# A change to a kernel

A Trainium2 kernel in Tile. Each change is traced through the code before it is run; then its result is given, and at the end why.

## The inputs

From the reference program:

~~~python
D_MODEL = 1024
BATCH = 1
SEQ = 256
DEPTH = 2
PLE_DIM = 256
N_EVEN = (DEPTH + 1) // 2
N_ODD = DEPTH // 2
DA_HEADS = 4
DA_HEAD_DIM = 64
DA_V_DIM = 2 * DA_HEAD_DIM
DA_QK_WIDTH = DA_HEADS * 2 * DA_HEAD_DIM
DA_WIDTH = DA_HEADS * DA_V_DIM
ROPE_THETA = 500000.0
ROT_DIM = DA_HEAD_DIM // 4
Q_BLOCK = 128
SC_WIDTH = 512
SC_WIDTH_CONV = 3
EVEN_IN_WIDTH = 3 * DA_QK_WIDTH // 2 * 2 // 2 * 0 + DA_QK_WIDTH * 2 + DA_WIDTH + 3 * SC_WIDTH
GM_WIDTH = D_MODEL
GM_GROUPS = 8
GM_GROUP_CH = GM_WIDTH // GM_GROUPS
GM_CHUNK = 128
D_FF = 2816
N_EXPERTS = 8
TOP_K = 2
MOE_BLOCK = 256
RMS_EPS = 1e-6
LN_EPS = 1e-5
HEAD_DIM = 64
D_MIX = D_MODEL
N_MIXERS = 4
N_GROUP_HEADS = D_MIX // (N_MIXERS * HEAD_DIM)
QB = 128
NEG = -1e30
TINY = 1e-30
BIG = 1e9
SWA_HEADS = N_GROUP_HEADS
SWA_KV_HEADS = 2
SWA_WINDOW = 128
MLA_HEADS = N_GROUP_HEADS
MLA_Q_RANK = 3 * D_MODEL // 16
MLA_KV_RANK = D_MODEL // 8
MLA_NOPE = 64
MLA_ROPE = 32
MLA_V = 64
ROPE_THETA_2 = 10000.0
NSA_CMP_LEN = 32
def setup_inputs(seed=0):
    out = dict(first_inputs(seed))
    for name, value in second_inputs(seed + 1).items():
        if name != "x":
            out[name + "_2"] = value
    return out
def setup_inputs(seed=0):
    import zlib
    import numpy as np
    out = dict(_drawn_inputs(seed))
    spreads = {}
    factors = {'ln_ple': 3.44,
     'c_ln_b': 4.944,
     'norm_mix_g_2': 8.0,
     'norm_mlp_g_2': 4.542,
     'b_ada_2': 2.674,
     'swa_sinks_2': 28.112,
     'mla_q_norm_g_2': 8.0,
     'mla_kv_norm_g_2': 8.0,
     'nsa_cmp_pos_k_2': 8.0,
     'nsa_cmp_pos_v_2': 31.15,
     'nsa_cmp_k_w1_2': 4.334,
     'nsa_cmp_k_w2_2': 4.198,
     'final_norm_g_2': 8.293}
    for name, (base, spread) in spreads.items():
        noise = np.random.default_rng([zlib.crc32(name.encode()), seed]).standard_normal(out[name].shape)
        drawn = base * np.exp(spread * noise) if base else spread * noise
        out[name] = jnp.asarray(drawn.astype(out[name].dtype))
    for name, factor in factors.items():
        out[name] = (out[name] * factor).astype(out[name].dtype)
    return out
~~~

## The kernel

This version passes the check below. Parts that the changes do not touch are left out, as marked.

~~~python
import contextlib
import math
import concourse.bass as bass
import concourse.tile as tile
from concourse import mybir
F32 = mybir.dt.float32
F32R = mybir.dt.float32r
BF = mybir.dt.bfloat16
I32 = mybir.dt.int32
U32 = mybir.dt.uint32
AF = mybir.ActivationFunctionType
OP = mybir.AluOpType
AX = mybir.AxisListType
PSUM = bass.MemoryType.PSUM
T = 256
D = 1024
KD = 8
DFF = 2816
NE = 8
NL = 4
# ... lines 21 to 26 left out
def _flat(ap):
    n = len(ap.shape)
# ... lines 29 to 33 left out
def experts():
    ch = []
    for f in range(6):
        for nm, w in (("m1", "moe_w1"), ("m3", "moe_w3")):
            if f < 5:
                for h in range(2):
                    ch.append(((nm, f, h), [128, 4, 512], w, 512 * h, 512, 512 * f, 512))
            else:
                ch.append(((nm, f, 0), [128, 8, 256], w, 0, D, 512 * f, 256))
        for h in range(2 if f < 5 else 1):
# ... lines 44 to 50 stand in the diff
    if f < 2:
        return [(nm, e, 2 * f + n, h) for h in range(2) for n in range(2)]
    return [(nm, e, 4, 0), (nm, e, 5, 0), (nm, e, 4, 1)]
def down_keys(e, f):
    if e < NL:
        return [("m2", e, f, h) for h in range(2 if f < 5 else 1)]
    return [("m2", e, 2 * f + n, h) for n in range(2) for h in range(2 if 2 * f + n < 5 else 1)]
def stream():
    ch = []
    def pack(key, nm, i, parts):
        ch.append((key, [128, KD, sum(n for _, n in parts)], [(nm, i, 0, D, c, n) for c, n in parts]))
    def cols(key, nm, i, c0, n=256):
        pack(key, nm, i, [(c0, n)])
    def rows(key, nm, i, r0, n=256):
        ch.append((key, [128, n // 128, D], [(nm, i, r0, n, 0, D)]))
# ... lines 66 to 86 left out
    for n in range(len(steps) + 1):
        keys = up_keys("m1", *steps[n]) + up_keys("m3", *steps[n]) if n < len(steps) else []
        keys += down_keys(*steps[n - 1]) if n else []
# ... lines 90 to 93 left out
    for l in range(2):
        for n, parts in enumerate((
# ... lines 96 to 98 left out
            pack((f"c{n}", l), "w_in_2", (l,), parts)
# ... lines 100 to 107 left out
def lay_out(inputs):
    import numpy as np
    ch = [c for c in stream() if c[2]]
    out = np.empty(sum(128 * s[1] * s[2] for _, s, _ in ch), np.float32)
    o = 0
    for _, shape, blocks in ch:
        n = 128 * shape[1] * shape[2]
        to = out[o:o + n].reshape(2, 128, shape[1] // 2, shape[2])
        c = 0
        for nm, i, r0, nr, c0, nc in blocks:
            w = inputs[nm][i][r0:r0 + nr, c0:c0 + nc]
            to[..., c:c + nc] = w.reshape(2, shape[1] // 2, 128, nc).transpose(0, 2, 1, 3)
# ... lines 120 to 122 left out
def lay_out_experts(inputs):
# ... lines 124 to 126 left out
    for n, (_, shape, nm, r0, nr, c0, nc) in enumerate(ch):
        w = inputs[nm][0, :, r0:r0 + nr, c0:c0 + nc].reshape(NE, 2, shape[1] // 2, 128, nc)
        out[:, 2 * n:2 * n + 2] = w.transpose(0, 1, 3, 2, 4).reshape(NE, 2, 128, 1024)
    return out
class Halves:
    def __init__(self, t):
        self.t, self.h = t, t[0].shape[1]
        self.shape = [128, self.h * len(t), t[0].shape[2]]
# ... lines 135 to 137 left out
class Prog:
    def __init__(self, tc, a, st, look=2, raw=3, dbg=None):
        self.tc, self.nc, self.a, self.st = tc, tc.nc, a, st
        self.dbg = dbg or {}
        self.look, self.nraw = look, raw
# ... lines 143 to 145 left out
    def pool(self, name, bufs=1, **k):
        return self.st.enter_context(self.tc.tile_pool(name=name, bufs=bufs, **k))
    def big(self, name, shape, dt=F32):
        return self.p8.tile(shape, dt, tag="B8", name=name)
    def psum(self, tag, name, shape=(128, 512), dt=F32):
        if tag not in self.banks:
            tag = "ac"
        pool = self.pm if tag in ("mm", "st") else self.pp
        return pool.tile(list(shape), dt, tag=tag, name=name, bufs=self.banks[tag])
    def mm(self, name, shape=(128, 512), dt=F32):
        return self.psum("mm", name, shape, dt)
    def ac(self, name, shape=(128, 512), dt=F32):
        return self.psum("ac", name, shape, dt)
# ... lines 159 to 167 left out
    def add(self, gen, follows=False):
        self.bgq.append((gen, follows))
# ... lines 170 to 178 left out
    def bg(self, n=1):
        for _ in range(n):
# ... lines 181 to 185 left out
            if self.bgq and len(self.active) < self.cap:
                g = self.bgq.pop(0)[0]
                try:
                    next(g)
                    self.active.append(g)
# ... lines 191 to 195 left out
    def plan(self):
        self.ch = stream()
        off = 0
        self.at = []
        for _, shape, blocks in self.ch:
            self.at.append(off)
            if blocks:
                off += 128 * shape[1] * shape[2]
        self.at_key = {c[0]: n for n, c in enumerate(self.ch)}
        self.at_expert = {c[0]: n for n, c in enumerate(experts())}
        self.i_load = self.i_split = self.i_get = 0
# ... lines 207 to 216 stand in the diff
        return self.ch[i][2] is None and self.ch[i][0][1] >= NL
    def packed(self, i, h):
        key, shape, blocks = self.ch[i]
        if blocks is None:
            n, src = 2 * self.at_expert[key[:1] + key[2:]] + h, self.a["moe"]
# ... lines 222 to 224 left out
        n = shape[1] * shape[2] // 2
        src = self.a["stream"]
        return bass.AP(tensor=src.tensor, offset=src.offset + self.at[i] + 128 * n * h, ap=[[n, 128], [1, n]])
    def _load(self):
        i = self.i_load
        _, shape, _ = self.ch[i]
        n = shape[1] // 2
        if self.extra:
            r = [x.rearrange("p (k n) -> p k n", k=n) for x in self.extra.pop(0)]
        else:
            home = next((x for x in self.homes if x["free"] and x["ok"](i)), None)
            if home is None:
                return False
            home["free"] -= 1
# ... lines 239 to 245 stand in the diff
        self.i_load += 1
        return True
    def leave(self, i):
        if i in self.at_home:
            self.at_home.pop(i)["free"] += 1
    def half(self, raw):
        nc = self.nc
        hi = self.p_hi.tile(raw.shape, F32R, tag="hi", name="hi")
        lo = self.p_lo.tile(raw.shape, F32R, tag="lo", name="lo")
        with self.after(*self.hold):
            nc.scalar.activation(hi, raw, AF.Copy)
            nc.vector.tensor_sub(lo, raw, hi.bitcast(F32))
        return hi, lo
    def _split(self, first=()):
        i = self.i_split
        raws = self.raws.pop(i)
        if self.plain(i):
            self.parts[i] = Halves(raws)
        else:
            hl = list(first) + [self.half(r) for r in raws[len(first):]]
            self.parts[i] = tuple(Halves([x[n] for x in hl]) for n in range(2))
            self.leave(i)
        self.i_split += 1
    def fill(self):
# ... lines 270 to 279 stand in the diff
            self._split()
            self.fill()
    def get(self, key):
        i = self.i_get
        assert self.ch[i][0] == key, (self.ch[i][0], key)
        self.fill()
        while self.i_split <= i:
            self._split()
            self.fill()
        self.i_get += 1
        if self.plain(i):
            self.got.append(i)
        return self.parts.pop(i)
# ... lines 293 to 295 left out
    def hilo(self, hi, lo, src):
        self.nc.scalar.activation(hi, src, AF.Copy)
        self.nc.vector.tensor_sub(lo, src, hi.bitcast(F32))
    def rsqrt(self, out, ss, inv_n, eps):
        nc = self.nc
        t = self.p_s.tile(list(ss.shape), F32, tag="rq1", name="rqt", bufs=1)
        ms = self.p_s.tile(list(ss.shape), F32, tag="rq2", name="rqm", bufs=1)
# ... lines 303 to 305 left out
    def newton(self, out, t, ms):
        nc = self.nc
        y = self.p_s.tile(list(ms.shape), F32, tag="rq4", name="rqy", bufs=1)
# ... lines 309 to 312 left out
    def mmT(self, ps, w, x, j, nk=KD, start=True, m=128):
# ... lines 314 to 322 left out
    def mmX(self, ps, x, w, tb, c0=0, nc_=256):
# ... lines 324 to 328 left out
        for k in range(KD):
            for p, q in ((xhi, whi), (xhi, wlo), (xlo, whi)):
                nc.tensor.matmul(ps, p[:, k, t], q[:, k, c0:c0 + nc_], start=n == 0, stop=n == 3 * KD - 1,
                                 skip_group_check=True)
                n += 1
    def xt(self, name, n=T):
        return self.p_x.tile([128, KD, n], F32R, tag="X", name=name)
    def out_pair(self, i, h):
# ... lines 337 to 339 left out
        ps = self.ac("oTp", (128, 2, 2, 128))
# ... lines 341 to 344 left out
        self.final.append(ps)
# ... lines 346 to 349 left out
        for b in range(2):
            for n, ps in enumerate(self.final):
# ... lines 352 to 359 left out
    def begin_x(self, g=None, sh=None, g2=None):
# ... lines 361 to 364 left out
        hi, lo = self.xt("xhi", n), self.xt("xlo", n)
        if sh is not None:
            self.nc.gpsimd.memset(hi[:, :, T + 1:].bitcast(F32), 0.0)
            self.nc.gpsimd.memset(lo[:, :, T + 1:].bitcast(F32), 0.0)
            self.hilo(hi[:, :, T], lo[:, :, T], sh)
        if g2 is not None:
            gg = self.p_s.tile([128, KD], F32, tag="gg", name="gg", bufs=1)
            self.nc.vector.tensor_mul(gg, g, g2)
            g = gg
        self.nx = (hi, lo, g, g2)
# ... lines 375 to 380 left out
    def prep_x(self, i, h):
        nc = self.nc
        hi, lo, g, _ = self.nx
        for j in range(2):
            k = 2 * i + j
            last = (nc.scalar.activation(hi[:, k, 0:T], h[:, j], AF.Identity, scale=g[:, k:k + 1]),
# ... lines 387 to 418 left out
    def get_r(self):
        nc = self.nc
        ssq = self.psum("st", "ssq", (128, 2, 2))
        for n, sq in enumerate(self.sqs):
# ... lines 423 to 443 left out
    def spread(self, rc):
        nc = self.nc
        dg = self.p_s.tile([128, 2, 128], F32, tag="diag", name="diag")
        ps = self.psum("st", "rsp", (128, T))
# ... lines 448 to 452 left out
        if self.nx[0].shape[2] > T:
# ... lines 454 to 457 left out
    def finish(self, i, ps, gate=None):
# ... lines 459 to 467 left out
    def outproj(self, keys, x, nxt, gate=None):
        for i in range(4):
# ... lines 470 to 472 left out
            ps = self.mm("op", (128, 2, T))
# ... lines 474 to 479 left out
    def ffn(self, nf, up, dkey, nxt, gate=None):
        acc = [self.ac(f"y{i}", (128, 2, T)) for i in range(4)]
        G = {}
        def down(f):
# ... lines 484 to 489 left out
            for dt in range(KD):
# ... lines 491 to 509 left out
        ghi = self.p_ph.tile([128, 2, T], F32R, tag="ghi", name="ghi", bufs=2)
        glo = self.p_ph.tile([128, 2, T], F32R, tag="glo", name="glo", bufs=2)
        return ghi, glo
    def setup(self):
        nc, a = self.nc, self.a
        self.p_c = self.pool("const")
# ... lines 516 to 524 stand in the diff
    def setup2(self):
        nc, a, c = self.nc, self.a, self.p_c
        self.hT = c.tile([128, KD, T], F32, name="hT")
        for i in range(4):
            nc.sync.dma_start(self.hT[:, 2 * i:2 * i + 2], a["xT"][:, 2 * i:2 * i + 2])
        self.sv = c.tile([128, 224], F32, name="sv_sb")
        nc.scalar.dma_start(self.sv, a["vec"])
        self.svo = dict(VEC)
# ... lines 533 to 549 left out
        for i in range(4):
            last = self.prep_x(i, self.hT[:, 2 * i:2 * i + 2])
            if i == 2:
                with self.after(*last):
                    h = self.half(self.raws[0][0])
# ... lines 555 to 559 left out
        self.first = last
# ... lines 561 to 598 left out
    def rope_tables(self, pos, freqs, nm):
# ... lines 600 to 602 left out
        for i, f in enumerate(freqs):
# ... lines 604 to 628 left out
    def rope(self, t1, t2, cos, sin, shape, pool, nm):
        nc = self.nc
        u = [pool.tile(list(shape), F32, tag=f"{nm}{i}", name=f"{nm}{i}") for i in range(4)]
# ... lines 632 to 637 left out
    def ple_proj(self, l):
        nc, a = self.nc, self.a
        pt, hi, lo = self.pt
# ... lines 641 to 649 left out
    def ple(self, l, nxt):
# ... lines 651 to 657 left out
        for i in range(4):
# ... lines 659 to 666 left out
            sg = self.p_ph.tile([128, 2, T], F32, tag="sg", name="sg", bufs=2)
# ... lines 668 to 698 left out
        ps = self.psum("st", "adaps", (128, 6, 8))
# ... lines 700 to 704 left out
        for _ in range(n):
# ... lines 706 to 808 left out
        ps = self.ac("onT", (128, 2, T))
# ... lines 810 to 835 left out
    def softmax(self, s, ps, op, dist, scale, nm, sm, sink=None):
# ... lines 837 to 848 left out
        ps = self.psum("pT", "pTp", (128, 384))
# ... lines 850 to 852 left out
    def da_head(self, h, qp, kT, v, oA):
        nc, p = self.nc, self.p_ph
        S = []
# ... lines 856 to 875 left out
        ps = self.ptrans(E[0], "w")
# ... lines 877 to 902 left out
    def gm_mixer(self):
# ... lines 904 to 906 left out
        v = self.big("gv", [128, 2, 1024])
        u = self.big("gu", [128, KD, T])
        xhi, xlo = self.xt("ghi8"), self.xt("glo8")
        sums = p.tile([128, 2, 4], F32, name="lns")
        for i in range(4):
            w = self.get(("cin", 4 + i))
            ps = self.mm("cv", (128, 2, 256))
# ... lines 914 to 922 left out
        def ln():
            mu = p.tile([128, 2], F32, name="lnmu")
            nc.vector.tensor_reduce(mu, sums, axis=AX.X, op=OP.add)
# ... lines 926 to 940 left out
        for i in range(4):
            w = self.get(("cin", i))
            ps = self.mm("cu", (128, 2, T))
# ... lines 944 to 949 left out
        for i in range(4):
            ps = self.ac("vs", (128, 2, 2, 128))
# ... lines 952 to 963 left out
    def moe(self, nxt):
        nc, a = self.nc, self.a
        p = self.p_ph
        rw = p.tile([128, 512], F32, tag="mg", name="rw", bufs=2)[:, :KD * NE].rearrange("p (k e) -> p k e", e=NE)
        nc.scalar.dma_start(rw, a["router_w"][0].rearrange("(k p) e -> p k e", p=128))
        rwh = p.tile([128, KD, NE], F32R, name="rwh")
        rwl = p.tile([128, KD, NE], F32R, name="rwl")
# ... lines 971 to 981 left out
        xtk = [self.xt(f"xtk{q}").rearrange("p (s b k) t -> p s b (k t)", s=2, b=2) for q in range(2)]
        def rows(s, b, q, f):
            ps = self.ac("xtp", (128, 512), F32R)
            for j in range(4):
                nc.tensor.transpose(ps[:, 128 * j:128 * j + 128], x[s][:, 4 * q + j, 128 * b:128 * b + 128],
                                    self.identr)
            return f(xtk[q][:, s, b], ps.bitcast(F32))
        def act(out, ps):
            return nc.scalar.activation(out, ps, AF.Copy)
        for s in range(2):
# ... lines 992 to 1000 stand in the diff
        self.mmT(lg, (rwh, rwl), x, 0, m=NE)
        lgs = p.tile([128, 512], F32, tag="mg", name="lgs", bufs=2)[:NE, :T]
        nc.vector.tensor_copy(lgs, lg)
        lp = self.mm("lg", (128, 2, NE))
        for b in range(2):
# ... lines 1006 to 1023 left out
        rk = self.mm("rk", (128, 3, NE))
# ... lines 1025 to 1040 left out
        nc.vector.tensor_reduce(place, w8, axis=AX.X, op=OP.add)
# ... lines 1042 to 1044 left out
        def placed(out, x):
            nc.vector.tensor_mul(w8, Pm, x[:, None, :].to_broadcast(sq))
            return nc.vector.tensor_reduce(out, w8, axis=AX.X, op=OP.add)
# ... lines 1048 to 1051 left out
        first = None
        over = p.tile([128, NE], F32, name="over")
        placed(over, cnt)
        nc.vector.tensor_scalar(over[:, NL:], over[:, NL:], 64.0, None, op0=OP.add)
        ovm = p.tile([128, 1], F32, name="ovm")
        nc.vector.tensor_reduce(ovm, over, axis=AX.X, op=OP.max)
# ... lines 1058 to 1067 left out
        def gates():
# ... lines 1069 to 1082 left out
            ghl = p.tile([128, 2, NE, 4], F32R, name="ghl", tag="ghl", bufs=1)
            self.hilo(ghl[:, :, :, 0], ghl[:, :, :, 1], gp)
            self.hilo(ghl[:, :, :, 2], ghl[:, :, :, 3], self.rc[:, :, None].to_broadcast([128, 2, NE]))
            return ghl
        io64 = p.tile([128, 2, 64], F32, name="io64")
        nc.gpsimd.iota(io64, pattern=[[0, 2], [1, 64]], base=0, channel_multiplier=0,
# ... lines 1089 to 1095 stand in the diff
                        nc.vector.tensor_scalar(S[:, b, n], io, float(off), rks[:, b, e:e + 1], op0=OP.add,
                                                op1=OP.is_equal)
                    else:
                        nc.vector.tensor_scalar(S[:, b, n], io, rks[:, b, e:e + 1], None, op0=OP.is_equal)
# ... lines 1100 to 1112 stand in the diff
                ps = self.ac("STp", (128, 2, T), F32R)
                for n in range(n0, n1):
                    for b in range(2):
# ... lines 1116 to 1159 stand in the diff
                    for b in range(2):
                        nc.tensor.matmul(ps, xtk[k // 4][:, s, b, 128 * (k % 4):128 * (k % 4) + 128], S[:, b, :, 0:64],
                                         start=s == 0 and b == 0, stop=s == 1 and b == 1)
                if k % 2:
                    nc.scalar.activation(g[:, k], ps, AF.Copy)
                else:
                    nc.vector.tensor_copy(g[:, k], ps)
                yield
            q = slotsT(S, es, ghl[0])
            for n, e in enumerate(es):
                xg[e] = g[:, :, n]
                sg[e] = q[0][:, n], q[1][:, n]
        for _ in gather(0):
            pass
        steps = moe_steps()
        G, Y = {}, {}
        def up(e, f, prev):
            n = 512 if f < 5 else 256
            H = []
            for nm in ("m1", "m3"):
                if nm == "m3" and prev:
                    gtrans(*prev)
                ps = self.mm("H", (128, 512))
                m = 0
                if e < NL:
                    g = xg[e]
                    for key in up_keys(nm, e, f):
                        whi, wlo = self.get(key)
                        for k in range(whi.shape[1]):
# ... lines 1189 to 1193 left out
                else:
                    g = xg[e]
                    keys = up_keys(nm, e, f)
                    w = {}
                    for h in range(2):
                        for key in keys[2 * h:2 * h + 2]:
                            w[key[2] % 2, key[3]] = self.get(key)
                        for k in range(4 * h, 4 * h + 4):
                            for q in range(2):
                                x = w.get((q, h)) if (q, h) in w else w[q, 0]
                                kk = k % x.shape[1]
                                c = x.shape[2]
                                nc.tensor.matmul(ps[64 * q:64 * q + 64, :c], g[:, k], x[:, kk], start=k == 0,
                                                 stop=k == KD - 1, skip_group_check=True)
# ... lines 1208 to 1210 left out
                H.append(ps)
            gs = sg[e][1]
            t = p.tile([128, 512], F32, tag="mg", name="mg", bufs=2)
            for z, c in ((slice(0, 128), n),) if e < NL or f < 2 else ((slice(0, 64), 512), (slice(64, 128), 256)):
                nc.scalar.activation(t[z, :c], H[0][z, :c], AF.Silu, scale=gs[z, 1:2])
                nc.vector.scalar_tensor_tensor(t[z, :c], H[1][z, :c], gs[z, 1:2], t[z, :c], op0=OP.mult, op1=OP.mult)
            G[e, f] = t
        GT = {}
        def gtrans(e, f):
            t = G.pop((e, f))
            ps = self.psum("gT", "gTp", (128, 4, 128))
            if e < NL:
# ... lines 1223 to 1225 left out
                hi = p.tile([128, 4, 128], F32R, tag="gth", name="gth", bufs=2)
                lo = p.tile([128, 4, 128], F32R, tag="gtl", name="gtl", bufs=2)
                self.hilo(hi[:, :nf], lo[:, :nf], ps[:, :nf])
                GT[e, f] = hi, lo
# ... lines 1230 to 1240 left out
        def down(e, f):
            if e < NL:
                hi, lo = GT.pop((e, f))
                if f == 0:
                    Y[e] = [self.psum("Y", "Y0", (128, 512)), self.psum("Y", "Y1", (128, 512))]
                for h, key in enumerate(down_keys(e, f)):
                    whi, wlo = self.get(key)
                    for q in range(2):
                        for k in range(2):
                            kk = 2 * h + k
                            for i, (l, r) in enumerate(((hi, whi), (hi, wlo), (lo, whi))):
                                nc.tensor.matmul(Y[e][q], l[:, kk], r[:, k, 512 * q:512 * q + 512],
# ... lines 1253 to 1257 left out
            if f == 0:
                Y[e] = self.psum("Y", "Ys", (128, 512))
            for key in down_keys(e, f):
                w = self.get(key)
                n = key[2] % 2
                for k in range(2):
                    kk = 2 * key[3] + k
                    for q in range(2):
                        nc.tensor.matmul(Y[e][64 * q:64 * q + 64], gt[:, kk, 64 * n:64 * n + 64],
# ... lines 1267 to 1270 left out
        def combine(e):
            yh = p.tile([128, D], F32R, tag="yh", name="yh", bufs=1)
            yl = p.tile([128, D], F32R, tag="yl", name="yl", bufs=1)
            y = Y.pop(e)
            ST, gs = sg[e]
            for q in range(2):
                sl = slice(512 * q, 512 * q + 512)
                t = p.tile([128, 512], F32, tag="mg", name="yg", bufs=2)
                nc.scalar.activation(t, y[q], AF.Identity, scale=gs[:, 0:1])
                self.hilo(yh[:, sl], yl[:, sl], t)
            yield
            for i in range(4):
                ps = self.ac("sc", (128, 2, T))
                for j in range(2):
                    k = 2 * i + j
                    for s, yy in enumerate((yh, yl)):
                        nc.tensor.matmul(ps[:, j], yy[:, 128 * k:128 * k + 128], ST, start=s == 0, stop=s == 1)
                h = self.hT[:, 2 * i:2 * i + 2]
                nc.vector.tensor_add(h, h, ps)
                yield
        def combine_plain(e):
            t = p.tile([128, 512], F32, tag="yh", name="ys", bufs=1)
            ST, gs = sg[e]
            ST = ST.bitcast(F32)
# ... lines 1295 to 1301 stand in the diff
                        z = slice(64 * q, 64 * q + 64)
                        nc.tensor.matmul(P[q][:, j], t[z, c:c + 128], ST[z], start=True, stop=True)
                for q in range(2):
                    h = self.hT[:, 4 * q + 2 * i:4 * q + 2 * i + 2]
                    nc.vector.tensor_add(h, h, P[q])
                if e == NE - 1:
                    if i == 0:
                        self.begin_x(*nxt)
                    for n in ((0,), (1, 2, 3))[i]:
                        self.prep(n)
                yield
# ... lines 1313 to 1324 stand in the diff
        for _ in combine_plain(NE - 1):
            pass
    def moe_rest(self, xtk, cni, eidi, slots, slotsT, gates):
        nc, a, tc = self.nc, self.a, self.tc
        p = self.p_ph
# ... lines 1330 to 1332 left out
        with tc.If(n > 128):
            xg = [p.tile([128, 4, 128], F32, tag="gtl", name="xg2", bufs=2) for _ in range(2)]
            W = [self.p_x.tile([128, 2048], F32, tag="X", name="w2") for _ in range(2)]
            Y = [self.psum("Y", "Y20"), self.psum("Y", "Y21")]
            H = [self.mm("H20"), self.mm("H21")]
            gT = self.mm("gT2", (128, 4, 128))
# ... lines 1339 to 1342 left out
            ghl = gates()
            nw = 0
            def load(key):
                nonlocal nw
                i = self.at_key[key]
                w = W[nw % 2]
                nw += 1
                for h in range(2):
                    nc.sync.dma_start(w[:, 1024 * h:1024 * h + 1024], self.packed(i, h))
                return w.rearrange("p (k n) -> p k n", k=self.ch[i][1][1])
# ... lines 1353 to 1359 stand in the diff
                            for b in range(2):
                                nc.tensor.matmul(ps[:, 128 * j:128 * j + 128], xtk[i][:, s, b, 128 * j:128 * j + 128],
                                                 S[:, b, 0], start=b == 0, stop=b == 1)
                    o = xg[i].rearrange("p a b -> p (a b)")
                    nc.vector.tensor_copy(o, P[0])
                    nc.vector.tensor_add(o, o, P[1])
                for f in range(6):
                    n = 512 if f < 5 else 256
                    for ps, nm in zip(H, ("m1", "m3")):
                        kk = 0
                        for h in range(n // 256):
                            w = load((nm, e, f, h))
                            for k in range(w.shape[1]):
                                nc.tensor.matmul(ps[:, :n], xg[kk // 4][:, kk % 4], w[:, k], start=kk == 0,
                                                 stop=kk == KD - 1)
                                kk += 1
                    nc.scalar.activation(t[:, :n], H[0][:, :n], AF.Silu, scale=gs[:, 0, 1:2])
                    nc.vector.scalar_tensor_tensor(t[:, :n], H[1][:, :n], gs[:, 0, 1:2], t[:, :n], op0=OP.mult,
# ... lines 1378 to 1381 left out
                    for h in range(n // 256):
                        w = load(("m2", e, f, h))
                        for q in range(2):
                            for k in range(2):
                                nc.tensor.matmul(Y[q], tt[:, 2 * h + k], w[:, k, 512 * q:512 * q + 512],
                                                 start=f == 0 and h == 0 and k == 0, stop=f == 5 and k == 1,
                                                 skip_group_check=True)
                for q in range(2):
                    nc.vector.tensor_scalar(y[q], Y[q], gs[:, 0, 0:1], None, op0=OP.mult)
                for i in range(4):
                    ps = P[i % 2].rearrange("p (a b) -> p a b", a=2)
                    for j in range(2):
                        k = 2 * i + j
                        nc.tensor.matmul(ps[:, j], y[k // 4][:, 128 * (k % 4):128 * (k % 4) + 128], ST[:, 0].bitcast(F32),
# ... lines 1396 to 1398 left out
    def small_weights(self, l):
# ... lines 1400 to 1402 left out
        def ld(nm, shape, src):
            t = p.tile(shape, F32, name=f"{nm}")
# ... lines 1405 to 1415 left out
    def group(self, ps, w, x, c0, m, bias, half=None):
# ... lines 1417 to 1422 left out
    def mix2(self, l):
# ... lines 1424 to 1430 left out
        ahi, alo = self.xt("ohi"), self.xt("olo")
# ... lines 1432 to 1434 left out
        def groups(key, *ms):
# ... lines 1436 to 1438 left out
            for m in ms:
                ps = self.mm("zp", (128, T + 2))
# ... lines 1441 to 1443 left out
                r.append((t, b))
# ... lines 1445 to 1450 left out
        def transposed(z, m, out, row0=0):
            ps = self.ac("zT", (128, 2, 128))
# ... lines 1453 to 1468 left out
        m1 = p.tile([128, T], F32, name="cq1")
# ... lines 1470 to 1472 left out
        ps = self.ac("z1T", (128, 2, 44))
# ... lines 1474 to 1483 left out
        def queries(key, nm, s0):
            t = p.tile([128, 2, T], F32, tag="qz", name=nm, bufs=3)
            for i, (z, b0) in enumerate(groups(key, 128, 128)):
                sc = self.qsc[:, 2 * s0 + i:2 * s0 + i + 1]
# ... lines 1488 to 1553 left out
    def pair(self, po, kt, i, q, k, v, dist, slopes, ahi, alo, sinks=None, gates=None, part=(True, True), scale=None):
        nc, p = self.nc, self.p_ph
        S = [self.psum(t, "S", (128, 384)) for t in ("S", "mm")]
# ... lines 1557 to 1569 left out
        if sinks is not None:
            es = p.tile([128, 2, 2], F32, tag="es", name="es", bufs=2)
# ... lines 1572 to 1584 left out
        for n in range(2):
            pp = self.ptrans(s[n], "w")
            pt.append(p.tile([128, 384], F32, tag="pt", name="pt", bufs=4))
# ... lines 1588 to 1603 left out
    def cmp_pair(self, po, i, q, slopes, ahi, alo, gates):
        nc, p = self.nc, self.p_ph
        assert self.compressed
        S = [self.psum(t, "Sc", (128, 2, 16)) for t in ("S", "mm")]
# ... lines 1608 to 1683 left out
    def mla_pre(self, l, m0, m1, mk_, kpe, ahi, alo):
# ... lines 1685 to 1693 left out
        ps = self.ac("mss", (128, 2, 2))
# ... lines 1695 to 1728 left out
        for h in range(4):
            ps = self.ac("mqT", (128, 512))
# ... lines 1731 to 1737 left out
        self.add_first([self.pair(po, 2, i, [qk[:, h, 0:256] for h in hs], [qk[:, h, 256:512] for h in hs],
                                  [vm[:, :, h] for h in hs], self.mb, None, ahi, alo, scale=96.0 ** -0.5)
                        for i, hs in enumerate(((0, 1), (2, 3)))])
# ... lines 1741 to 1747 left out
    def mlp2(self, l):
# ... lines 1749 to 1751 left out
        def up(f):
            w = self.get(("up", l, f))
            P = []
            for j in range(2):
                ps = self.mm("up", (128, T + 2))
                self.mmT(ps, w, x, 128 * j)
                P.append(ps)
            t = p.tile([128, 2, T], F32, tag="gu", name="gu", bufs=2)
            c = p.tile([128, 2], F32, tag="gc", name="gc", bufs=2)
            for j in range(2):
                nc.vector.tensor_copy(c[:, j:j + 1], P[j][:, T:T + 1])
                nc.vector.tensor_mul(t[:, j], P[j][:, :T], self.r)
# ... lines 1764 to 1770 left out
    def ffn1(self):
        nc = self.nc
        x = self.nx[0:2]
        def up(f):
            H = []
            for nm in ("f1", "f3"):
                w = self.get((nm, f))
                ps = self.mm("H", (128, 2, T))
                for j in range(2):
                    self.mmT(ps[:, j], w, x, 128 * j)
                H.append(ps)
# ... lines 1782 to 1793 left out
    def phase(self, name, nbig, **banks):
        tp = self.tc.tile_pool
        with tp(name="ph_" + name, bufs=1, reuse_waits="tile") as p, \
                tp(name="big_" + name, bufs=nbig, reuse_waits="tile") as p8, \
                tp(name="ps_" + name, bufs=1, space=PSUM, reuse_waits="tile") as pp:
            self.p_ph, self.p8, self.pp = p, p8, pp
            self.banks = dict(mm=3, st=1, ac=4)
            self.banks.update(banks)
            yield
    @contextlib.contextmanager
    def more_raw(self, name, side, n):
        with self.tc.tile_pool(name=name, bufs=2 * n, side=side, reuse_waits="tile") as pool:
            h = self.home(pool, n, ok=lambda i: i < self.i_raw2)
            yield
            assert h["free"] == n
        self.homes.remove(h)
    def build(self):
# ... lines 1811 to 1814 left out
        with self.phase("pre", 1):
            self.setup2()
        with self.phase("da", 2):
# ... lines 1818 to 1820 left out
        with self.tc.tile_pool(name="ada0", bufs=2, reuse_waits="tile") as pool:
            self.adas = self.ada(pool, 0)
            with self.phase("ffn", 1):
                self.ffn1()
            self.dump("h2", self.hT)
            with self.phase("ple0", 1):
                self.ple(0, (self.col("ln_mix", 1),))
            self.dump("h3", self.hT)
            raw2 = self.more_raw("raw2", "right", 2)
            raw2.__enter__()
            with self.phase("gm", 2):
                x = self.gm_mixer()
                self.rows = False
                self.outproj([("cout", i) for i in range(4)], x, (self.col("ln_ffn", 1),))
# ... lines 1835 to 1841 stand in the diff
        with self.phase("ple1", 1):
            self.late_consts()
            self.ple(1, self.mod_in(0, 0) + (self.col("final_norm"),))
        for l in range(2):
            with self.phase(f"m{l}", 2, S=1, oT=1, ac=2):
# ... lines 1847 to 1849 left out
            with self.phase(f"f{l}", 1), self.tc.tile_pool(name=f"ada1{l}", bufs=2, reuse_waits="tile") as pool:
# ... lines 1851 to 1859 left out
def tables(inputs):
# ... lines 1861 to 1869 left out
    r = {
        "stream": lay_out(inputs),
        "moe": lay_out_experts(inputs),
        "vec": vec,
        "xT": inputs["x"][0].T.reshape(KD, 128, T).transpose(1, 0, 2),
# ... lines 1875 to 1887 left out
def kernel(**inputs):
# ... lines 1889 to 1895 left out
    for name, x in ins.items():
        x = _np.ascontiguousarray(x)
        arrays[f"in_{name}_dram"] = x
        args[name] = nc.dram_tensor(f"in_{name}_dram", x.shape, mybir.dt.from_np(x.dtype), kind="ExternalInput").ap()
# ... lines 1900 to 1904 left out
~~~

## The check

Each version is built for the chip and then run in the instruction-level simulator with its race detector on. The run must end, and the outputs must be finite and agree with the reference within bounds. A version can fail by a data race, a semaphore race, a deadlock, NaN or inf, wrong values, a read of memory that it has not written, or a refusal by the build. The simulator fills memory that was never written with NaN and refuses most reads of bytes that still belong to an earlier tile. Tile gives a tile its slot at its first write; tiles of one tag take their slots in the order in which the code first writes them, while other ready work may be reordered; a deadlock over slots is found when the kernel is built. The race detector takes semaphore waits and drains, with what follows from them, as order. Queue order serves between TensorE's matmuls and transposes, except in the row-tile case below; on another engine it does not order a compute instruction's write after an earlier compute instruction's read, whatever the distance. It also counts as data races, when nothing orders them, two engines on one PSUM bank and 32-partition quadrant, reads included; two matmuls from different row tiles of one tiling mode into one bank and quadrant; and two Pool instructions in which different Q7 cores both read or both write the same 16 partitions, the cores being counted from each operand's start partition. A wait on an engine's compute instruction covers its earlier compute instructions. Most reads of SBUF or PSUM bytes last written under another tensor's name are refused, padding included.

## Change 1, to the kernel above

~~~diff
--- before.py
+++ after.py
@@ -44,7 +44,16 @@
             ch.append((("m2", f, h), [128, 2, D], "moe_w2", 512 * f + 256 * h, 256, 0, D))
     return ch
 def moe_steps():
-    return [(e, f) for e in range(NL) for f in range(6)] + [(e, f) for e in range(NL, NE) for f in range(3)]
+    a = [(e, f) for e in range(NL) for f in range(6)]
+    b = [(e, f) for e in range(NL, NE) for f in range(3)]
+    r, n = a[:3], 3
+    for i, x in enumerate(b):
+        r.append(x)
+        m = 3 + (len(a) - 3) * (i + 1) // (len(b) - 1)
+        r += a[n:m]
+        n = max(n, m)
+    assert r[-1] == b[-1] and len(r) == len(a) + len(b)
+    return r
 def up_keys(nm, e, f):
     if e < NL:
         return [(nm, e, f, h) for h in range(2 if f < 5 else 1)]
@@ -207,10 +216,8 @@
         self.raws, self.parts = {}, {}
         self.homes, self.at_home, self.extra, self.got = [], {}, [], []
         self.i_raw2 = self.at_key["pple", 1]
-        self.i_plain = self.at_key["m1", NL, 0, 0], self.i_raw2
-        self.i_three = self.at_key[down_keys(NL - 1, 5)[-1]]
-    def home(self, pool, chunks, tag="raw", ok=lambda i: True):
-        r = dict(pool=pool, free=chunks, tag=tag, ok=ok)
+    def home(self, pool, chunks, ok=lambda i: True):
+        r = dict(pool=pool, free=chunks, ok=ok)
         self.homes.append(r)
         return r
     def plain(self, i):
@@ -239,7 +246,7 @@
             self.homes.remove(home)
             self.homes.append(home)
             self.at_home[i] = home
-            r = [home["pool"].tile([128, n, shape[2]], F32, tag=home["tag"], name=f"raw{i}{h}") for h in range(2)]
+            r = [home["pool"].tile([128, n, shape[2]], F32, tag="raw", name=f"raw{i}{h}") for h in range(2)]
         for h in range(2):
             self.nc.sync.dma_start(_flat(r[h]), self.packed(i, h))
         self.raws[i] = r
@@ -270,10 +277,8 @@
         while self.i_load < len(self.ch) and self._load():
             pass
     def may_split(self):
-        if self.i_split not in self.raws or self.plain(self.i_split):
-            return self.i_split in self.raws
-        return len([i for i in self.parts if not self.plain(i)]) < self.look and \
-            not any(x["tag"] != "raw" and x["free"] < x["all"] for x in self.homes if "all" in x)
+        return self.i_split in self.raws and (
+            self.plain(self.i_split) or len([i for i in self.parts if not self.plain(i)]) < self.look)
     def pump(self):
         self.fill()
         while self.i_split < len(self.ch) and self.may_split():
@@ -516,9 +521,6 @@
         self.home(self.pool("raw", 2 * self.nraw), self.nraw)
         self.p_hi = self.pool("hi", 2 * self.look + 2)
         self.p_lo = self.pool("lo", 2 * self.look + 2)
-        for pool, tag in ((self.p_hi, "hi"), (self.p_lo, "lo")):
-            self.home(pool, self.look + 1, tag, lambda i: self.i_get > self.i_three + 1 and i < self.i_plain[1] - 6)
-            self.homes[-1]["all"] = self.look + 1
         self.p_s = self.pool("small", 2)
         self.p_x = self.pool("x", 4)
         self.pm = self.pool("pm", 1, space=PSUM)
@@ -992,9 +994,8 @@
             for b, f in ((0, nc.vector.tensor_copy), (1, act)):
                 rows(s, b, 0, f)
         self.fill()
-        for _ in range(2):
-            t = self.big("xbig", [128, 2048])
-            self.extra.append([t[:, 0:1024], t[:, 1024:2048]])
+        t = self.big("xbig", [128, 2048])
+        self.extra.append([t[:, 0:1024], t[:, 1024:2048]])
         self.extra.append([p.tile([128, D], F32, tag=t, name="x" + t, bufs=1) for t in ("yh", "yl")])
         self.fill()
         lg = self.mm("lgT", (NE, T))
@@ -1089,7 +1090,8 @@
                        allow_small_or_imprecise_dtypes=True)
         io64 = io64.rearrange("p a b -> p (a b)")
         def slots(es, off=0, io=io8):
-            S = p.tile([128, 2, len(es), 128], F32R, tag="ST" if off else "S", name="S", bufs=2 if off else 1)
+            S = p.tile([128, 2, len(es), 128], F32R, tag="ST" if off else "S" if len(es) == 1 else "Ss", name="S",
+                       bufs=2 if off else 1)
             for n, e in enumerate(es):
                 for b in range(2):
                     if off:
@@ -1100,13 +1102,14 @@
             return S
         def slotsT(S, es, ghl):
             m = len(es)
-            ST = p.tile([128, m, T], F32R, tag="ST", name="ST", bufs=2)
+            z = "" if m == 1 else "s"
+            ST = p.tile([128, m, T], F32R, tag="ST" + z, name="ST", bufs=2 if m == 1 else 1)
             pg = self.psum("st", "gsp", (128, m, 2, 2))
             for n, e in enumerate(es):
                 for b in range(2):
                     nc.tensor.matmul(pg[:, n].rearrange("p a b -> p (a b)"), S[:, b, n], ghl[:, b, e],
                                      start=b == 0, stop=b == 1)
-            gs = p.tile([128, m, 2], F32, tag="gs", name="gs", bufs=2)
+            gs = p.tile([128, m, 2], F32, tag="gs" + z, name="gs", bufs=2 if m == 1 else 1)
             nc.vector.tensor_reduce(gs, pg, axis=AX.X, op=OP.add)
             for n0 in range(0, m, 2):
                 n1 = min(n0 + 2, m)
@@ -1116,44 +1119,38 @@
                         nc.tensor.transpose(ps[:, n - n0, 128 * b:128 * b + 128], S[:, b, n], self.identr)
                 nc.vector.tensor_copy(ST[:, n0:n1], ps[:, 0:n1 - n0].bitcast(F32))
             return ST, gs
-        first = slots((0, 1))
+        first = slots((0,))
         self.moe_rest(xtk, cni, eidi, slots, slotsT, gates)
         xg, sg, ghl = {}, {}, []
-        def gather(pair):
-            es = (2 * pair, 2 * pair + 1)
-            S = slots(es) if pair else first
+        def gather(e):
+            S = slots((e,)) if e else first
             last = [None, None]
-            if pair % 2:
-                g = [self.big("xgh", [128, KD, 2, 128], F32R), self.big("xgl", [128, KD, 2, 128], F32R)]
-            else:
-                g = [self.xt(n).rearrange("p k (e t) -> p k e t", e=2) for n in ("xgh", "xgl")]
-            for i in range(4):
+            g = self.p_x.tile([128, 2, KD, 128], F32R, tag="X", name="xg")
+            for i in range(2):
                 for s in range(2):
-                    ps = self.psum("ac" if s or pair else "mm", "xgp", (128, 2, 256))
-                    for j in range(2):
+                    ps = self.psum("ac" if s or e else "mm", "xgp", (128, 4, 128))
+                    for j in range(4):
                         for b in range(2):
-                            k = 2 * i + j
-                            nc.tensor.matmul(ps[:, j], xtk[k // 4][:, s, b, 128 * (k % 4):128 * (k % 4) + 128], S[:, b],
+                            nc.tensor.matmul(ps[:, j], xtk[i][:, s, b, 128 * j:128 * j + 128], S[:, b, 0],
                                              start=b == 0, stop=b == 1)
-                    o = g[s][:, 2 * i:2 * i + 2].rearrange("p a b c -> p a (b c)")
+                    o = g[:, s, 4 * i:4 * i + 4]
                     if s:
                         last[0] = nc.scalar.activation(o, ps, AF.Copy)
                     else:
                         last[1] = nc.vector.tensor_copy(o, ps)
                     yield
-            if not pair:
+            if not e:
                 with self.after(*last):
                     ghl.append(gates())
-            q = slotsT(S, es, ghl[0])
-            for n, e in enumerate(es):
-                xg[e] = [x[:, :, n] for x in g]
-                sg[e] = q[0][:, n], q[1][:, n]
+            ST, gs = slotsT(S, (e,), ghl[0])
+            xg[e] = g[:, 0], g[:, 1]
+            sg[e] = ST[:, 0], gs[:, 0]
         def gather_plain():
             es = range(NL, NE)
             n = len(es)
             S = slots(es, io=io64)
             yield
-            g = self.p_x.tile([128, KD, n, 64], F32, tag="X", name="xs")
+            g = self.big("xs", [128, KD, n, 64])
             for k in range(KD):
                 ps = self.ac("xgp", (128, n, 64))
                 for s in range(2):
@@ -1295,7 +1292,7 @@
             nc.scalar.activation(t, Y.pop(e), AF.Identity, scale=gs[:, 0:1])
             yield
             for i in range(2):
-                P = [self.ac("sc", (128, 2, T)) for _ in range(2)]
+                P = [self.psum(t, "sc", (128, 2, T)) for t in ("ac", "mm")]
                 for j in range(2):
                     c = 256 * i + 128 * j
                     for q in range(2):
@@ -1313,12 +1310,14 @@
         for n, (e, f) in enumerate(steps):
             prev = steps[n - 1] if n else None
             up(e, f, prev)
-            if e < NL and e % 2 and f == 1:
-                self.add(gather(e // 2 + 1) if e < NL - 1 else gather_plain())
+            if n == 0:
+                self.add(gather_plain())
+            if e < NL - 1 and f == 1:
+                self.add(gather(e + 1))
             if prev:
                 down(*prev)
-                if f == 0:
-                    self.add((combine if e <= NL else combine_plain)(e - 1))
+                if prev == (prev[0], 5 if prev[0] < NL else 2):
+                    self.add((combine if prev[0] < NL else combine_plain)(prev[0]))
         gtrans(*steps[-1])
         down(*steps[-1])
         self.drain()
@@ -1353,7 +1352,7 @@
             for e, off in [(e, 128) for e in range(NL)] + [(e, o) for e in range(NL, NE) for o in (64, 192)]:
                 S = slots((e,), off)
                 ST, gs = slotsT(S, (e,), ghl)
-                P = [self.ac("P20"), self.ac("P21")]
+                P = [self.ac("P20"), self.psum("Y", "P21")]
                 for i in range(2):
                     for j in range(4):
                         for s, ps in enumerate(P):
@@ -1835,7 +1834,7 @@
                 self.rows = True
                 self.mods(32)
         self.dump("h4", self.hT)
-        with self.more_raw("raw3", "left", 1), self.phase("moe", 2, Y=2, ac=2):
+        with self.more_raw("raw3", "left", 2), self.phase("moe", 1, Y=3, ac=1):
             self.moe((self.col("ln_ple", 1),))
         raw2.__exit__(None, None, None)
         self.dump("h5", self.hT)
~~~

### Trace

1. Hunks in order.
- `moe_steps`: interleaves the 24 split steps with the 12 plain steps; `stream()` follows the same list.
- `plan`, `home`, `_load`, `may_split`, `setup`: the homes in "hi"/"lo" go; every chunk tile from a home has tag "raw".
- `moe` head: one `xbig` in "B8" instead of two.
- `slots`, `slotsT`: new tags "Ss", "STs", "gss", bufs 1, for four experts.
- `gather`: one expert, `g` [128,2,8,128] in "X", PSUM (128,4,128).
- `gather_plain`: `xs` moves from "X" to "B8".
- `combine_plain`: `P` from "ac" and "mm".
- Step loop: new points for gather and combine.
- `moe_rest`: `P[1]` from tag "Y".
- `build`: raw3 has 2 chunks, B8 1 slot, Y=3, ac=1.

2. Order. `m = 3 + 21*(i+1)//11` gives 4, 6, 8, 10, 12, 14, 16, 18, 20, 22, 24, 25; `a[24:25]` is empty, so the assert holds with 36 steps. Positions: (0,0)=0, (0,1)=1, (0,2)=2, (4,0)=3, (0,3)=4, (4,1)=5, (0,4)=6, (0,5)=7, (4,2)=8, (1,0)=9, (1,1)=10, (5,0)=11, (5,2)=17, (1,5)=16, (2,0)=18, (6,0)=20, (2,5)=25, (6,2)=26, (3,0)=27, (7,0)=29, (3,5)=34, (7,2)=35. `up` of n then `down` of n-1 matches `keys += down_keys(*steps[n - 1])`, so the assert in `get` holds.

3. Are `xg[4]` and `sg[4]` set by step 3? `gather_plain` is queued at n=0 and has 9 yields, then `slotsT`. `gather(1)` is queued at n=1 with 4 yields and is needed at step 9. The `bg` calls and `cap` are left out, so the count cannot be formed; three steps of six chunks each lie before step 3.

4. PSUM banks. `pm`: mm 3 + st 1; phase pool: Y 3 + ac 1; total 8. "gT" is not in `banks`, so `psum` maps it to "ac". Each new tile is 4·128·4 = 2048 bytes, one bank. Y lifetimes: Y[0] (2 banks) first written at step 1, popped by `combine(0)` queued at step 8; Y[4] written at step 4, read by `combine_plain(4)` queued at step 9; Y[1] needs two slots at step 10, Y[5] one at step 12. `y = Y.pop(e)` and both activations precede the first `yield` of `combine`, so one start frees both. Peak is 3 if the generators start within a step.

5. One "ac" bank. Each user writes and reads its tile between two yields: `xgp` then copy, `STp` then `tensor_copy`, `sc` then `tensor_add`. `gtrans` reads its tile in `hilo` at once. In `combine_plain`, P[0] and P[1] are written from `t[z]`, z = 0:64 and 64:128, different row tiles, and sit in different tags, hence different banks. P[1] in "mm" is the third slot beside H[0], H[1], released before the `yield`. A third needs all three free of older H, whose readers `Silu` and `scalar_tensor_tensor` do not depend on P.

6. "B8" with one slot. `xbig` is written by the DMAs of the next chunk loaded. `self.extra` is popped at the `fill` right after, so it holds an early MoE chunk. Is it plain? Homes before it hold 3+2+2 = 7 chunks, minus finished splits; steps 0 to 2 alone have 4+6+6 split chunks, so chunk 8 to 10 is split by step 1. `xs` is first written after the first yield of `gather_plain`. If that is traced at step 1 ahead of the split of the `xbig` chunk, the copy into `g[:, 0]` waits for the slot while holding the only "ac" bank, and `gtrans(0,0)` needs that bank. The split needs "hi"/"lo" slots (6 halves, three chunks). Keys: m1(0,0,0..1), m3(0,0,0..1), m1(0,1,0..1), m3(0,1,0..1), m2(0,0,0..1). With `look` 2, two chunks are already split, 7 in homes, so `xbig` holds about index 9, m2(0,0,1). Its split needs chunk 6, m3(0,1,0), consumed; those matmuls are traced after `gtrans(*prev)` (`if nm == "m3" and prev`). "ac" tiles are first written in code order. If `xgp` for k=0 is traced before `gtrans(0,0)`, a cycle forms: copy waits B8, B8 waits the split, the split waits m3(0,1) matmuls into H, and "hi" slots for the m2 chunks. The m3 matmuls do not read gT data, and Tile may reorder ready work, so chunks 6 and 7 can be consumed and chunk 9 split into a freed slot: live halves are chunks 8 and 9 plus one more. The slot then frees without `gtrans`; no cycle on this count.

7. The yh/yl extra holds the next chunk, about index 10, m1(0,2,0), split; it is free long before `combine(0)` at step 8.

8. Plain chunks in "raw" homes. Step 3 takes 4+4 keys plus `down` of a plain step 4. In `up`, `w` holds q chunks per h; two are fetched per h, and h=1 for f=2 reuses `w[1, 0]`. Homes total 7 chunks. Release goes through `self.got`, in lines left out. Each pool's "raw" tag has 2n slots and `free` counts n; Tile frees any slot on release. A mix of quickly split and longer-held chunks stays within `free`. `assert h["free"] == n` for raw3 rests on `ok` (`i < i_raw2`), unchanged.

9. "X", 4 slots. `xtk` holds 2 throughout the gathers; xhi/xlo are read last by `mmT(lg...)`. `xg[0]` and `xg[1]` take the other two; `gather(2)` is queued at step 10, after `up(0,5)` at step 7 freed xg[0]. `begin_x` comes in the last combine, after xtk and xg[2] are done. `g` is 2·8·128·4 = 8 KiB, equal to `xt`. Index check: `xtk[i][:, s, b, 128j]` is k = 4i+j, copied to `g[:, s, 4i:4i+4]`, and `xg[e] = g[:,0], g[:,1]` gives hi, lo indexed by k.

10. "ST"/"gs", 2 slots: e0, e1 (step 1), e2 at step 10 needs `combine(0)` finished, queued at step 8, ahead of it. "S" bufs 1 is released after `slotsT`. "yh" is shared by `combine` and `combine_plain`; `combine(0)` at 8 and `combine_plain(4)` at 9 could overlap only if `cap` exceeds 1: `ys` waits for the matmuls of `combine(0)`, which need "ac" tiles in code order. If the plain P[0] were traced between them, its first write depends on `ys`: a cycle. The same adjacency existed between `combine(3)` and later ones only at three steps' distance. Here it is one step, with 5 yields to run; `cap` and the `bg` count are left out.

11. `moe_rest`. "Y": Y20, Y21, P21 = 3. "ac": `STp`, then P20, live until the last `ps = P[i % 2]`; the next `STp` follows it. "ST" with `off`: S and ST, 2 slots, m == 1 keeps tag and bufs. "S": `first` is alive outside, unused inside. The banks fit.

12. SBUF. raw3 +8 KiB, B8 −8 KiB; "S" 2→1 KiB (formerly sized 4 KiB for four experts), "Ss" 4 KiB, "ST" 2×4→2×1, "STs" 4 KiB: net about −1 KiB.

13. Accumulation. Y[4] and Y[0] sit in separate banks, so interleaved `start` flags do not clear each other's bits. `hT` additions are ordered by Tile; the last combine is expert 7, after `self.drain()`, and `combine(3)` is queued at step 35 before it.

14. Weighing. No fault is certain from the printed lines. The open risks are slot deadlocks: `xs` on the single B8 slot while holding the single "ac" bank (step 6, closed by the split not needing gT), and "yh" (step 10). The riskiest new allocation is the pair P[0] and P[1] in `combine_plain`, closed by `for t in ("ac", "mm")`. A pass is the likelier outcome, a build deadlock next.

Verdict before the run: it passes the check (chance of passing: 57 in 100).

### Result

The version passed the check.

## Why change 1 passed

A near version deadlocked:

~~~text
DeadlockException: Deadlock detected!
Tile S_5859 (needed by I-5860, InstTensorScalarPtr from kernel.py::1097) is waiting for a slot of tag 'ST' of pool 'ph_moe' (bufs=2); all of that tag's slots are held by ST_5551, S_5548.
Tile P21_5562 (needed by I-5565, InstMatmult from kernel.py::1358) is waiting for a slot of tag 'ac' of pool 'ps_moe' (bufs=1); all of that tag's slots are held by P20_5561.
If the tiles on a line above must be live at the same time, raise bufs= for their tag or give some of them another tag.
  line 1898, in kernel: with tile.TileContext(nc) as tc:
~~~

From that version to this one:

~~~diff
--- before.py
+++ after.py
@@ -1091,5 +1091,6 @@
         io64 = io64.rearrange("p a b -> p (a b)")
         def slots(es, off=0, io=io8):
-            S = p.tile([128, 2, len(es), 128], F32R, tag="ST" if off else "S", name="S", bufs=2 if off else 1)
+            S = p.tile([128, 2, len(es), 128], F32R, tag="ST" if off else "S" if len(es) == 1 else "Ss", name="S",
+                       bufs=2 if off else 1)
             for n, e in enumerate(es):
                 for b in range(2):
@@ -1102,5 +1103,6 @@
         def slotsT(S, es, ghl):
             m = len(es)
-            ST = p.tile([128, m, T], F32R, tag="ST", name="ST", bufs=2)
+            z = "" if m == 1 else "s"
+            ST = p.tile([128, m, T], F32R, tag="ST" + z, name="ST", bufs=2 if m == 1 else 1)
             pg = self.psum("st", "gsp", (128, m, 2, 2))
             for n, e in enumerate(es):
@@ -1108,5 +1110,5 @@
                     nc.tensor.matmul(pg[:, n].rearrange("p a b -> p (a b)"), S[:, b, n], ghl[:, b, e],
                                      start=b == 0, stop=b == 1)
-            gs = p.tile([128, m, 2], F32, tag="gs", name="gs", bufs=2)
+            gs = p.tile([128, m, 2], F32, tag="gs" + z, name="gs", bufs=2 if m == 1 else 1)
             nc.vector.tensor_reduce(gs, pg, axis=AX.X, op=OP.add)
             for n0 in range(0, m, 2):
@@ -1351,5 +1353,5 @@
                 S = slots((e,), off)
                 ST, gs = slotsT(S, (e,), ghl)
-                P = [self.ac("P20"), self.ac("P21")]
+                P = [self.ac("P20"), self.psum("Y", "P21")]
                 for i in range(2):
                     for j in range(4):
~~~

The change cuts "ac" to one bank (`Y=3, ac=1`), so every place that keeps two "ac" tiles live together was at risk. In `moe_rest`, `nc.vector.tensor_add(o, o, P[1])` needs P[1], while P[0] is written again at `i = 1` and in `ps = P[i % 2]`. The two must therefore coexist. The rule comes from the message: tiles that are live at the same time need that many slots in their tag.

The near version kept `self.ac("P21")`. `P21_5562` waited for the one "ac" slot held by `P20_5561`, and P20 cannot be released before accesses that follow the add of P21. The message's other line likely follows from this: `S_5859`, the next trip's slot tile, waits on "ST" (bufs=2), held by `S_5548` and `ST_5551`, whose readers include the blocked matmuls. The build found the cycle, so no program existed. With `ac=2`, the earlier kernel had room for both tiles.

The line that removes the reported "ac" wait is `P = [self.ac("P20"), self.psum("Y", "P21")]`. "Y" holds Y20, Y21 and P21 in its three slots, and the next `STp` takes "ac" after P20's last read. The total stays 3+1+3+1 = 8 banks, which the Trainium skill's page "PSUM — Partial Sum Buffer" gives as the number per partition. `combine_plain` is split the same way by `for t in ("ac", "mm")`; no run of a version with `ac=1` and without that line is shown. The two versions also differ in the tags "Ss", "STs" and "gss" for the four plain experts; the message names none of those tiles, so the runs do not show what these lines do alone.

On a chip. No chip run of this version is shown, and a pass in the simulator leaves that open.

The trace in hindsight. The forecast was right. Step 11 decided it: Y20, Y21 and P21 fill three "Y" slots and P20 alone holds "ac". Step 14 did not rank this place first.

Step 10's "three steps' distance" stands: in the old order `combine(3)` is queued at (4,0), step 24, and `combine_plain(4)` at (5,0), step 27. Three details are false, and none changes the verdict. Step 3 says "three steps of six chunks each", but step 0 has no `down` and takes four, so the count is 4+6+6. Step 9 says that xhi/xlo are read last by `mmT(lg...)`, but only `rows(s, b, 0, f)` stands before it, so the transposes that fill `xtk[1]` read `x` in later, left-out lines. Step 12 gives "S" as 2→1 KiB; the tag was sized 4 KiB, so it is 4→1, and the net of about −1 KiB holds with that figure.

Steps 3, 8 and 10 rested on left-out lines (`bg`, `cap`, `self.got`). Step 6 guessed the chunk in `xbig` as "about index 9". The pass settles these doubts for this build: `xg[4]` is ready at step 3, and neither "B8" nor "yh" forms a slot cycle.

To carry over. When a change lowers the slot count of a PSUM tag, list every place that allocates from that tag, conditional blocks included. Check that no more tiles of it must be live together than the new count.
